# A change to a kernel

A Trainium2 kernel in raw Bass. Each change is traced through the code before it is run; then its result is given, and at the end why.

## The inputs

From the reference program:

~~~python
D_MODEL = 1024
BATCH = 1
SEQ = 1024
DEPTH = 2
N_META = 16
N_MIXERS = 2
N_CONV_LAYERS = (DEPTH + 1) // 2
N_GLA_LAYERS = DEPTH // 2
DN_ALPHA = (2 * DEPTH) ** 0.25
DN_BETA = (8 * DEPTH) ** -0.25
LN_EPS = 1e-5
RMS_EPS = 1e-6
CONV_CH = D_MODEL
CONV_TAPS = 31
CONV_IN = 3 * CONV_CH
GLA_HEADS = 4
GLA_DK = D_MODEL // 2
GLA_DV = D_MODEL
GLA_HK = GLA_DK // GLA_HEADS
GLA_HV = GLA_DV // GLA_HEADS
GLA_GATE_RANK = 16
GLA_TAU = 16.0
GLA_CHUNK = 64
GLA_IN = 2 * GLA_DK + 2 * GLA_DV + GLA_GATE_RANK
DEPTH_2 = 1
D_PLE = 256
D_MIX = D_MODEL
ATTN_HEADS = 8
HEAD_DIM = 64
D_ATTN = ATTN_HEADS * HEAD_DIM
POOL_WINDOWS = (2, 4, 8, 16)
POOL_GROUPS = len(POOL_WINDOWS)
D_POOL = D_MIX - D_ATTN
POOL_CH = D_POOL // POOL_GROUPS
D_IN = 3 * D_ATTN + ATTN_HEADS + D_POOL
D_FF = int(math.ceil(8 * D_MODEL / 3 / 256) * 256)
Q_BLOCK = 128
_drawn_inputs = setup_inputs
def setup_inputs(seed=0):
    out = dict(first_inputs(seed))
    for name, value in second_inputs(seed + 1).items():
        if name != "x":
            out[name + "_2"] = value
    return out
def setup_inputs(seed=0):
    import zlib
    import numpy as np
    out = dict(_drawn_inputs(seed))
    spreads = {}
    factors = {'conv_b_in': 8.0,
     'conv_b_dw': 8.0,
     'conv_norm_g': 8.0,
     'conv_norm_b': 8.0,
     'gla_b_a': 8.0,
     'gla_norm_g': 25.161,
     'g_ple_2': 3.591,
     'conv_b_out': 2.79}
    for name, (base, spread) in spreads.items():
        noise = np.random.default_rng([zlib.crc32(name.encode()), seed]).standard_normal(out[name].shape)
        drawn = base * np.exp(spread * noise) if base else spread * noise
        out[name] = __import__('jax').numpy.asarray(drawn.astype(out[name].dtype))
    for name, factor in factors.items():
        out[name] = (out[name] * factor).astype(out[name].dtype)
    return out
~~~

## The kernel

This version passes the check below. Parts that the changes do not touch are left out, as marked.

~~~python
from contextlib import ExitStack
import concourse.bass as bass
from concourse import mybir
ALU = mybir.AluOpType
ACT = mybir.ActivationFunctionType
F32 = mybir.dt.float32
F32R = mybir.dt.float32r
I32 = mybir.dt.int32
P = 128
D = 1024
SEQ = 1024
META = 16
T = META + SEQ
KT = D // P
NX = SEQ // P
HALF = 512
TAPS = 31
SIDE_TAPS = 7
PAD = TAPS - 1
ALPHA = 4 ** 0.25
LN_EPS = 1e-5
RMS_EPS = 1e-6
UNIT = 256
GH, GK, GV = 4, 128, 256
TAU = 16.0
# ... lines 26 to 46 stand in the diff
    def step(self, eng, ins):
        self.n += 1
        ins.then_inc(self.sem, 1)
        eng.wait_ge(self.sem, self.n)
def after(eng, sem, value, base=0):
    if value > 0:
        eng.wait_ge(sem, base + value)
def hybrid_block(nc, I, out):
    ctx = ExitStack()
    with ctx:
        base = (nc.sbuf_base + 31) // 32 * 32
        def at(name, shape, off, dt=F32):
            return nc.alloc_sbuf_tensor_at(name, shape, dt, offset=base + off)
        def sem(name):
            return ctx.enter_context(nc.semaphore(name))
        C0 = 0
        A0 = 3200
        A1 = A0 + KT * T * 4
        S0 = A0 + 2 * KT * T * 4
        SLOT = 2 * KT * UNIT * 4
        W0 = S0 + 3 * SLOT
        O0 = W0 + 16384
        Z0 = O0 + KT * T * 4
# ... lines 70 to 80 left out
        raw = at("raw", [P, KT, UNIT], W0)
        raw_z = at("raw_z", [P, KT, UNIT], Z0 + KT * (T + PAD) * 4)
        SLOTS = [S0, S0 + SLOT, S0 + 2 * SLOT, Z0, Z0 + SLOT, W0]
        wh = [at(f"wh{s}", [P, KT, UNIT], o, F32R) for s, o in enumerate(SLOTS)]
        wl = [at(f"wl{s}", [P, KT, UNIT], o + SLOT // 2, F32R) for s, o in enumerate(SLOTS)]
        wh_rows, wl_rows = [[w[:].rearrange("p k n -> p (k n)").rearrange("p (f n) -> p f n", f=2) for w in part] for part in (wh, wl)]
# ... lines 87 to 145 left out
        mix_t = at("mix_t", [P, KT, SEQ], A0)
        mo_raw = at("mo_raw", [P, KT, D], S0)
        mo_h = at("mo_h", [P, KT, D], Z0, F32R)
        mo_l_pool, mo_l_v6 = at("mo_l_pool", [P, 4, D], S0 + 2 * SLOT, F32R), at("mo_l_v6", [P, NX, 4, P], W0, F32R)
        B0 = A0 + KT * SEQ * 4
        scaled7 = [at(f"scaled7_{s}", [P, D], B0 + s * 4096) for s in range(2)]
        normed7 = [at(f"normed7_{s}", [P, D], B0 + 8192 + s * 4096) for s in range(2)]
        rows7 = [at(f"rows7_{s}", [P, D], B0 + 16384 + s * 4096) for s in range(2)]
        raw_f = at("raw_f", [P, KT, UNIT], B0 + 24576)
# ... lines 155 to 174 stand in the diff
        sq9e = at("sq9e", [P, D], O0 + 16384)
        PS = ctx.enter_context(nc.psum_tensor("PS", [P, 8, 512], F32))
        def banks(b, n, cols=None):
            return PS[:, b:b + n, :].rearrange("p b n -> p (b n)")[:, 0:cols or n * 512]
        def blocks(b):
            return PS[:, b:b + 2, :].rearrange("p b (q n) -> p (b q) n", n=P)
        h1_rows = nc.dram_tensor("h1_rows", (SEQ, D), F32, kind="Internal").ap()
        h2_rows = nc.dram_tensor("h2_rows", (SEQ, D), F32, kind="Internal").ap()
        h3_rows = nc.dram_tensor("h3_rows", (SEQ, D), F32, kind="Internal").ap()
# ... lines 184 to 190 left out
        def unit_src(w, col):
            return w[:, col:col + UNIT].rearrange("(k p) n -> p k n", p=P)
        raw_ready, unit_hi, unit_ready = sem("raw_ready"), sem("unit_hi"), sem("unit_ready")
        turned, part_hi, part_lo = sem("turned"), sem("part_hi"), sem("part_lo")
        H1, N5, N7 = 9, 18, 26
        dense_done, dense_left = sem("dense_done"), sem("dense_left")
        row_var, row_std = sem("row_var"), sem("row_std")
# ... lines 198 to 204 stand in the diff
        ROWS5, ROWS7, ROWS9 = 48, 112, 176
        H1_OUT, H2_OUT, H3_OUT, OUT = [32, 48, 48], [32, 48], [96, 112], [160, 176]
        dve_own, act_own, pool_own = Chain(sem("dve_own")), Chain(sem("act_own")), Chain(sem("pool_own"))
        raw_z_ready, raw_f_ready = sem("raw_z_ready"), sem("raw_f_ready")
        def raw_of(u):
# ... lines 210 to 214 left out
        def load_rows(sp, u, w, q):
            buf, ready, _ = raw_of(u)
            sp.dma_start(buf[:].rearrange("p k n -> p (k n)").rearrange("p (f n) -> p f n", f=2),
                         w[q * UNIT:(q + 1) * UNIT, :].rearrange("(f p) n -> p f n", p=P)).then_inc(ready, 16)
        def load_unit(sp, u):
            buf, ready, units = raw_of(u)
            if u != units[0]:
                sp.wait_ge(unit_ready, units[units.index(u) - 1] + 1)
            if u < 8:
                for s in range(2):
                    sp.dma_start(raw[:, :, s * P:(s + 1) * P], I["conv_w_in"][0][:, u * P + s * D:u * P + s * D + P]
                                       .rearrange("(k p) n -> p k n", p=P)).then_inc(raw_ready, 16)
                return
            if u < U_CO:
                src = unit_src(I["conv_w_in"][0], 2 * D + (u - 8) * UNIT)
# ... lines 230 to 232 left out
            elif u in U_GO:
                load_rows(sp, u, I["gla_w_out"][0], U_GO.index(u))
                return
            elif u < U_AQK:
                src = unit_src(I["gla_w_in"][0], (u - U_GQK if u < U_GR else U_GR - U_GQK + U_R.index(u)) * UNIT)
            elif u < U_AU:
                src = unit_src(I["w_in_2"][0], (u - U_AQK) * UNIT)
            elif u < U_AV:
                src = unit_src(I["w_in_2"][0], 3 * HALF + AH + (u - U_AU) * UNIT)
# ... lines 242 to 254 stand in the diff
            return 16 * (units.index(u) + 1 + (min(u + 1, 8) if u not in U_Z + U_F else 0))
        def unit_high(act, u, slot):
            buf, ready, _ = raw_of(u)
            act.wait_ge(ready, raw_count(u))
            nc.scalar.copy(wh[slot][:], buf[:]).then_inc(unit_hi, 1)
        def unit_low(pool, u, slot):
            pool.wait_ge(unit_hi, u + 1)
            nc.gpsimd.tensor_tensor(wl[slot][:], raw_of(u)[0][:], wh[slot][:].bitcast(F32), ALU.subtract).then_inc(unit_ready, 1)
        def split_unit(pool, u, slot):
            buf, ready, _ = raw_of(u)
            pool.wait_ge(ready, raw_count(u))
            nc.gpsimd.tensor_copy(wh[slot][:], buf[:]).then_inc(unit_hi, 1)
            unit_low(pool, u, slot)
        def split_unit_fast(dve, u, slot):
            buf, ready, _ = raw_of(u)
            dve.wait_ge(ready, raw_count(u))
            nc.vector.tensor_copy(wh[slot][:], buf[:]).then_inc(unit_hi, 1)
            dve.wait_ge(unit_hi, u + 1)
            nc.vector.tensor_tensor(wl[slot][:], buf[:], wh[slot][:].bitcast(F32), ALU.subtract).then_inc(unit_ready, 1)
        def products(terms, chunks, out_of):
            for n, (sh, sl, mh, ml) in enumerate(terms):
                for m, (s, x) in enumerate(((sh, mh), (sh, ml), (sl, mh))):
                    for c, (c0, cn) in enumerate(chunks):
                        last = nc.tensor.matmul(out_of(c, cn), s, x[:, c0:c0 + cn], start=n == 0 and m == 0,
                                                stop=n == len(terms) - 1 and m == 2)
            return last
        def channel_part(h, l, t, chunks, c, bank, x=(xh, xl)):
            c0, cn = chunks[c]
            cols = slice(t * P, (t + 1) * P)
            return products([(h[:, k, cols], l[:, k, cols], x[0][:, k, c0:c0 + cn], x[1][:, k, c0:c0 + cn]) for k in range(KT)],
                            [(0, cn)], lambda _, n: PS[:, bank + c, 0:n])
        def channel_tile(h, l, t, chunks, bank, x=(xh, xl)):
            return products([(h[:, k, t * P:(t + 1) * P], l[:, k, t * P:(t + 1) * P], x[0][:, k, :], x[1][:, k, :])
                             for k in range(KT)], chunks, lambda c, cn: PS[:, bank + c, 0:cn])
# ... lines 289 to 291 left out
        def dense_split(act_of, w_of, bank):
            return products([act_of(k) + w_of(k) for k in range(KT)], [(0, HALF), (HALF, HALF)], lambda c, cn: PS[:, bank + c, :])
        def dense_stage(act_of, w_of, bank, first=False, last=False):
            for k in range(KT):
                for half in range(2):
                    ins = nc.tensor.matmul(PS[:, bank + half, :], act_of(k), w_of(k)[:, half * HALF:(half + 1) * HALF],
                                           start=first and k == 0, stop=last and k == KT - 1)
            return ins
# ... lines 300 to 313 left out
        def inputs_sync(sp):
            rows = [(0, TAPS, I["conv_w_dw"][0]), (TAPS, 1, I["conv_b_dw"]), (TAPS + 1, 1, I["conv_norm_g"]),
# ... lines 316 to 318 left out
            for t, (c0, n) in enumerate(TILES):
                after(sp, turned, t - 3)
                src = meta_rows if t == 0 else row_tile(x_rows, t - 1)
# ... lines 322 to 370 left out
        def out_of_banks(eng_op, dst, bank, width=352, cols=T):
# ... lines 372 to 374 left out
        VEC_TAPS = TAPS - SIDE_TAPS
# ... lines 376 to 508 left out
            def low(c):
                c0, cn = CHUNKS4[c]
                dve.wait_ge(gated_hi, c + 1)
                cols = slice(c0, c0 + cn)
                nc.vector.tensor_tensor(xl[:, :, cols], fine(c), xh[:, :, cols].bitcast(F32), ALU.subtract).then_inc(gated_lo, 1)
# ... lines 514 to 549 left out
            def high(c):
                c0, cn = CHUNKS4[c]
                act.wait_ge(conv_gated, c + 1)
                nc.scalar.copy(xh[:, :, c0:c0 + cn], fine(c)).then_inc(gated_hi, 1)
# ... lines 554 to 572 left out
        QK_SLOTS = (4, 1, 0, 1)
# ... lines 574 to 652 left out
            def low(t):
                c0, n = TILES[t]
                dve.wait_ge(part_hi, H1 + t + 1)
                nc.vector.tensor_tensor(xl[:, :, c0:c0 + n], blocks(6)[:, :, 0:n],
                                        xh[:, :, c0:c0 + n].bitcast(F32), ALU.subtract).then_inc(part_lo, 1)
# ... lines 658 to 673 left out
            def high(t):
                c0, n = TILES[t]
                act.wait_ge(turned, H1 + t + 1)
                nc.scalar.copy(xh[:, :, c0:c0 + n], blocks(6)[:, :, 0:n]).then_inc(part_hi, 1)
# ... lines 678 to 832 left out
        R_STEPS = 3 * KT
# ... lines 834 to 975 left out
        def gla_vector(dve):
# ... lines 977 to 993 left out
            def exponents(c, g):
# ... lines 995 to 997 left out
                for l in GROUPS[g]:
# ... lines 999 to 1002 left out
                    last = nc.vector.tensor_tensor(e[:, :, 1, :], x[:, :, 1, :], ref, ALU.subtract)
# ... lines 1004 to 1017 left out
            for c in range(len(TILES)):
# ... lines 1019 to 1040 left out
                if c < NX:
# ... lines 1042 to 1045 left out
                    else:
                        dve.wait_ge(o_done, c)
                        for h in range(GH):
                            last = nc.vector.scalar_tensor_tensor(out=state[:, h, :], in0=state[:, h, :],
# ... lines 1050 to 1057 left out
        def gla_pool(pool):
            for c, (c0, n) in enumerate(TILES):
# ... lines 1060 to 1065 left out
                for g, group in enumerate(GROUPS):
                    pool.wait_ge(arg_exp, 2 * (c - 1) + g + 1)
                    for l in group:
                        e, ql, kl = head_blocks(level_arg(l), l), head_blocks(q, l), head_blocks(k, l)
                        nc.gpsimd.tensor_tensor(e[:, :, :, 0, :], e[:, :, :, 0, :], kl[:, :, :, 0, :], ALU.mult)
                        last = nc.gpsimd.tensor_tensor(e[:, :, :, 1, :], e[:, :, :, 1, :], ql[:, :, :, 1, :], ALU.mult)
# ... lines 1072 to 1203 left out
            def high(j):
                act.wait_ge(turned, N5 + j + 1)
                nc.scalar.copy(xh[:, :, j * P:(j + 1) * P], blocks(6)).then_inc(part_hi, 1)
# ... lines 1207 to 1225 left out
            def low(j):
                cols = slice(j * P, (j + 1) * P)
                dve.wait_ge(part_hi, N5 + j + 1)
                nc.vector.tensor_tensor(xl[:, :, cols], blocks(6), xh[:, :, cols].bitcast(F32), ALU.subtract).then_inc(part_lo, 1)
# ... lines 1230 to 1366 left out
        w_high, w_low, x_high, x_low = (sem(s) for s in ("w_high", "w_low", "x_high", "x_low"))
# ... lines 1368 to 1377 left out
        def step(s):
            turn, h = divmod(s, AH)
            return NX - 1 - turn, turn, h
# ... lines 1381 to 1675 left out
        (ff_tile, y7_std, h3_done, h3_std, n7_done) = (
            sem(s) for s in ("ff_tile", "y7_std", "h3_done", "h3_std", "n7_done"))
# ... lines 1678 to 1707 left out
        def mix_out_tensor(pe):
# ... lines 1709 to 1712 left out
            def mix_products(q, e, halves=(0, 1)):
                for k in range(4 * e, 4 * e + 4):
                    for m in range(3):
                        for half in halves:
                            ins = mix_product(q, e, k, m, half)
# ... lines 1718 to 1742 left out
            part = lambda t, c: channel_part(wh[0], wl[0], t, CHUNKS2, c, 2 * t, (xh7, xl7))
# ... lines 1744 to 1755 left out
        def mix_out_scalar(act):
            def high(j):
                act.wait_ge(turned, N7 + j + 1)
                nc.scalar.copy(xh7[:, :, block_cols(row_of(j))], blocks(6)).then_inc(part_hi, 1)
# ... lines 1760 to 1786 left out
        def mix_out_vector(dve):
# ... lines 1788 to 1792 left out
            def low(j):
                cols = block_cols(row_of(j))
                dve.wait_ge(part_hi, N7 + j + 1)
                nc.vector.tensor_tensor(xl7[:, :, cols], blocks(6), xh7[:, :, cols].bitcast(F32), ALU.subtract)\
                    .then_inc(part_lo, 1)
            for j in range(NX):
# ... lines 1799 to 1802 left out
                nc.vector.scalar_tensor_tensor(out=y[:], in0=banks(half_bank(j, 1), 2), scalar=mix_ss[:, j, 1:2], in1=y[:],
                                               op0=ALU.mult, op1=ALU.add).then_inc(dense_left, 1)
# ... lines 1805 to 1810 left out
                nc.vector.tensor_tensor(x[:], x[:], y[:], ALU.add).then_inc(h3_done, 1)
# ... lines 1812 to 1814 left out
                dve_own.step(dve, nc.vector.reciprocal(stat[:, 18:19], stat[:, 17:18]))
                nc.vector.scalar_tensor_tensor(out=normed7[j % 2][:], in0=rows7[j % 2][:], scalar=stat[:, 18:19],
                                               in1=gain7[1][:], op0=ALU.mult, op1=ALU.mult).then_inc(n7_done, 1)
                if j == 1:
                    inverses(NX - 1, NX)
            low(NX - 2)
            low(NX - 1)
# ... lines 1822 to 1953 stand in the diff
                sp.dma_start(rows9[s][:], row_tile(h3_rows, s)).then_inc(rows_in[s], 16)
            for j in range(NX):
                s = j % 2
                if j + 2 < NX:
                    sp.wait_ge(h4_done, j + 1)
                    sp.dma_start(rows9[s][:], row_tile(h3_rows, j + 2)).then_inc(rows_in[s], 16)
                sp.wait_ge(out_ready, j + 1)
                sp.dma_start(row_tile(out[0], j), out_row[s][:]).then_inc(rows_out[s], 16)
            for s in range(2):
# ... lines 1963 to 1970 stand in the diff
                                               ident[:])
            last.then_inc(p_turned, 1)
        def final_tensor(pe):
            def embed(j):
                after(pe, e_n, j)
                for k in range(2):
                    for half in range(2):
                        last = nc.tensor.matmul(PS[:, 6 + half, :], p_t[:, k, j * P:(j + 1) * P],
                                                w_ple_proj[:, k, half * HALF:(half + 1) * HALF], start=k == 0, stop=k == 1)
                last.then_inc(e_done, 1)
            def turn(j):
                pe.wait_ge(h4_done, j + 1)
                after(pe, act9_lo, j)
# ... lines 1984 to 1999 stand in the diff
                    turn(j + 1)
# ... lines 2001 to 2017 stand in the diff
            def high(j):
                act.wait_ge(h4_turned, j + 1)
                after(act, dense_done, j - 1, Y9)
                nc.scalar.copy(act9h[j % 2][:], blocks(4)).then_inc(act9_hi, 1)
            def embed_norm(j):
                act.wait_ge(e_done, j + 1)
                act_own.step(act, nc.scalar.activation(sq9e[:], banks(6, 2), ACT.Square, accum_out=stat[:, 3:4]))
# ... lines 2025 to 2030 left out
            for j in range(NX):
# ... lines 2032 to 2035 left out
                act.wait_ge(dense_done, Y9 + j + 1)
# ... lines 2037 to 2040 left out
        def final_vector(dve):
# ... lines 2042 to 2057 left out
            def low(j):
                dve.wait_ge(act9_hi, j + 1)
                nc.vector.tensor_tensor(act9l[j % 2][:], blocks(4), act9h[j % 2][:].bitcast(F32), ALU.subtract).then_inc(act9_lo, 1)
# ... lines 2061 to 2079 left out
        def _(sp):
# ... lines 2081 to 2091 left out
        def _(pe):
# ... lines 2093 to 2106 left out
        def _(act):
# ... lines 2108 to 2169 left out
~~~

## The check

Each version is built for the chip and then run in the instruction-level simulator with its race detector on. The run must end, and the outputs must be finite and agree with the reference within bounds. A version can fail by a data race, a semaphore race, a deadlock, NaN or inf, wrong values, a read of memory that it has not written, or a refusal by the build. The simulator fills memory that was never written with NaN and refuses most reads of bytes that still belong to an earlier tile.

## Change 1, to the kernel above

~~~diff
--- before.py
+++ after.py
@@ -26,21 +26,17 @@
 RANK = 16
 LEVELS = 7
 AH, AD = 8, 64
-FGROUPS = 11
+FPAIRS = 22
 MASKED = 1e30
 BIG = 3e38
 TILES = [(0, META)] + [(META + P * j, P) for j in range(NX)]
 CHUNKS3 = [(0, 352), (352, 352), (704, 336)]
 CHUNKS4 = [(0, 176), (176, 176), (352, 352), (704, 336)]
 CHUNKS2 = [(0, 512), (512, 512)]
-U_CONV, U_CO, U_GQK, U_GV, U_GR, U_AQK, U_AU, U_AV, U_FFN, U_END = 0, 12, 16, 20, 24, 32, 36, 38, 40, 73
+U_CONV, U_CO, U_GQK, U_GV, U_GR, U_AQK, U_AU, U_AV, U_FFN, U_END = 0, 12, 16, 20, 24, 32, 36, 38, 40, 42
 U_R, U_GO = (U_GR, U_GR + 1, U_GR + 2, U_GR + 4), (U_GR + 3, U_GR + 5, U_GR + 6, U_GR + 7)
 U_Z = (U_CO + 1, U_CO + 3, U_GQK, U_GQK + 1, U_GO[0], U_GO[1], U_GO[3])
 U_F = (U_FFN, U_FFN + 1)
-def u_gate(g):
-    return U_FFN if g == 0 else U_FFN + 2 + 3 * (g - 1)
-def u_down(g):
-    return U_FFN + 4 + 3 * g if g < FGROUPS - 1 else U_END - 1
 class Chain:
     def __init__(self, sem):
         self.sem, self.n = sem, 0
@@ -155,20 +151,26 @@
         gain7 = [at(f"gain7_{s}", [P, D], Z0 + 32768 + s * 4096) for s in range(2)]
         xh7 = at("xh7", [P, KT, SEQ], O0, F32R)
         xl7 = at("xl7", [P, KT, SEQ], A0, F32R)
-        ffh = [at(f"ffh{b}", [P, 2, SEQ], B0 + b * 16384, F32R) for b in range(2)]
-        ffl = [at(f"ffl{b}", [P, 2, SEQ], B0 + b * 16384 + 8192, F32R) for b in range(2)]
         ff_acc = at("ff_acc", [P, NX, D], Z0)
-        ff_silu = at("ff_silu", [P, 2, SEQ], Z0 + 32768)
-        ff_prod = [at(f"ff_prod{t}", [P, SEQ], W0 + 8192 + t * 4096) for t in range(2)]
-        ple_raw = at("ple_raw", [P, KT, D], O0)
-        ple_h, ple_l = at("ple_h", [P, KT, D], S0 + SLOT, F32R), at("ple_l", [P, KT, D], A0, F32R)
-        p_stage = at("p_stage", [P, NX, 2 * P], Z0 + 32768)
-        p_t = at("p_t", [P, 2, SEQ], W0 + 8192)
+        scratch = at("scratch", [P, 4, HALF], Z0 + 32768)
+        ffh, ffl = at("ffh", [P, SEQ], W0 + 8192, F32R), at("ffl", [P, SEQ], W0 + 12288, F32R)
+        dn_raw = at("dn_raw", [P, D], S0)
+        dnh, dnl = at("dnh", [P, D], S0 + 4096, F32R), at("dnl", [P, D], S0 + 8192, F32R)
+        ring4 = [at(f"ring4_{n}", [P, 4, P], S0 + 12288 + 2048 * n, F32R) for n in range(2)]
+        SUM_AT = {1: S0 + 2 * SLOT, 2: B0 + 16384, 3: B0, 4: S0 + SLOT}
+        sum_h = {n: at(f"sum{n}_h", [P, 4, HALF], o, F32R) for n, o in SUM_AT.items()}
+        sum_l = {n: at(f"sum{n}_l", [P, 4, HALF], o + 8192, F32R) for n, o in SUM_AT.items()}
+        sum_f = {n: at(f"sum{n}_f", [P, 4, HALF], o + 8192) for n, o in SUM_AT.items()}
+        ple_raw = [at("ple_raw0", [P, 4, D], B0 + 16384), at("ple_raw1", [P, 4, D], S0 + 2 * SLOT)]
+        ple_h = [at("ple_h0", [P, 4, D], B0, F32R), at("ple_h1", [P, 4, D], S0 + SLOT, F32R)]
+        ple_l = [at("ple_l0", [P, 4, D], B0 + 16384, F32R), at("ple_l1", [P, 4, D], S0 + 2 * SLOT, F32R)]
+        p_stage = at("p_stage", [P, KT, D], O0)
+        p_t = at("p_t", [P, 2, SEQ], Z0 + 32768)
         w_ple_proj = at("w_ple_proj", [P, 2, D], W0)
-        gain9 = [at(f"gain9_{s}", [P, D], B0 + 16384 + s * 4096) for s in range(2)]
-        rows9 = [at(f"rows9_{s}", [P, D], B0 + 24576 + s * 4096) for s in range(2)]
-        act9h = [at(f"act9h_{s}", [P, KT, P], S0 + s * 8192, F32R) for s in range(2)]
-        act9l = [at(f"act9l_{s}", [P, KT, P], S0 + 4096 + s * 8192, F32R) for s in range(2)]
+        gain9 = [at(f"gain9_{s}", [P, D], A0 + s * 4096) for s in range(2)]
+        rows9 = [at(f"rows9_{s}", [P, D], A0 + 8192 + s * 4096) for s in range(2)]
+        act9h = [at(f"act9h_{s}", [P, KT, P], A0 + 16384 + s * 8192, F32R) for s in range(2)]
+        act9l = [at(f"act9l_{s}", [P, KT, P], A0 + 20480 + s * 8192, F32R) for s in range(2)]
         out_row = [at(f"out_row{s}", [P, D], O0 + s * 4096) for s in range(2)]
         e_row = at("e_row", [P, D], O0 + 8192)
         sq9 = at("sq9", [P, D], O0 + 12288)
@@ -198,7 +200,7 @@
         Y5, Y7, Y9 = 9, 17, 25
         matrix_in, gain_in = sem("matrix_in"), sem("gain_in")
         matrix_hi, matrix_lo = sem("matrix_hi"), sem("matrix_lo")
-        M9 = 0
+        M9 = 4
         W9 = 16
         G5, G6, G7, G9 = 48, 96, 160, 192
         rows_in, rows_out = [sem(f"rows_in{s}") for s in range(3)], [sem(f"rows_out{s}") for s in range(3)]
@@ -242,13 +244,7 @@
             elif u < U_FFN:
                 src = unit_src(I["w_in_2"][0], 2 * HALF + (u - U_AV) * UNIT)
             else:
-                n = u - U_FFN - 2
-                if u == U_END - 1 or (n >= 0 and n % 3 == 2):
-                    g = FGROUPS - 1 if u == U_END - 1 else n // 3
-                    load_rows(sp, u, I["w_ffn_down_2"][0], g)
-                    return
-                g, up = (0, u - U_FFN) if n < 0 else (1 + n // 3, n % 3)
-                src = unit_src(I["w_ffn_up_2" if up else "w_ffn_gate_2"][0], g * UNIT)
+                src = unit_src(I["w_ffn_up_2" if u > U_FFN else "w_ffn_gate_2"][0], 0)
             sp.dma_start(buf[:], src).then_inc(ready, 16)
         def raw_count(u):
             units = raw_of(u)[2]
@@ -1822,132 +1818,351 @@
         def mix_out_pool(pool):
             for j in (1, 3):
                 unit_low(pool, U_FFN + j // 2, j // 2)
-        (gate_left, up_left, ff_hi, ff_lo, dn_tile, dn_left, acc_zero) = (
-            sem(s) for s in ("gate_left", "up_left", "ff_hi", "ff_lo", "dn_tile", "dn_left", "acc_zero"))
+        (silu_done, combined, ff_hi, ff_lo, dn_tile, dn_left, sum_made) = (
+            sem(s) for s in ("silu_done", "combined", "ff_hi", "ff_lo", "dn_tile", "dn_left", "sum_made"))
         HALVES = 2 * NX
+        OPS0, PROD0, SILU0, COMB0, TERM0 = U_FFN + 2, 4, 2, 2, sum(2 * g + 4 for g in range(4)) + NX
+        DN0 = NX
+        OP_SLOT = (0, 1, 2, 3, 4, 0, 1)
+        def ring(o):
+            n = OP_SLOT[o]
+            if n == 4:
+                return ring4[0][:], ring4[1][:]
+            return tuple(x[:, n, HALF:].rearrange("p (k n) -> p k n", k=4) for x in (xh7, xl7))
+        B11, B12, B21, B22 = (raw[:, 4 * k:4 * k + 4, n * P:(n + 1) * P] for k in range(2) for n in range(2))
+        OP_AT = (B11, B11, B21, B11, B12, B22, B21)
+        def act_part(k, n):
+            return tuple(x[:, 4 * k:4 * k + 4, n * HALF:(n + 1) * HALF] for x in (xh7, xl7))
+        ACT_OF = (lambda: act_part(0, 0), lambda: (sum_h[2], sum_l[2]), lambda: act_part(1, 0), lambda: (sum_h[1], sum_l[1]),
+                  lambda: (sum_h[3], sum_l[3]), lambda: (sum_h[4], sum_l[4]), lambda: act_part(1, 1))
+        OP_BANK = (0, 1, 0, 2, 3, 4, 5)
+        def dn_place(n, by_rows=False):
+            return divmod(n, 2) if by_rows else (n % NX, n // NX)
+        def op_ready(i, o):
+            return i * 7 + (OPS0 + o + 1)
+        def prod_done(i, o):
+            return i * 7 + (PROD0 + o + 1)
+        def silu_at(i, n):
+            return i * 3 + (SILU0 + n)
+        def comb_at(i, n):
+            return i * 9 + (COMB0 + n)
         def ffn_sync(sp):
+            def load_pair(q):
+                for n, name in enumerate(("w_ffn_gate_2", "w_ffn_up_2")):
+                    sp.dma_start(raw[:, :, n * P:(n + 1) * P], I[name][0][:, q * P:(q + 1) * P].rearrange("(k p) n -> p k n", p=P))\
+                        .then_inc(raw_ready, 16)
+            def load_down(q):
+                sp.dma_start(dn_raw[:], I["w_ffn_down_2"][0][q * P:(q + 1) * P, :]).then_inc(raw_f_ready, 16)
             sp.wait_ge(dense_done, Y7 + NX)
-            for u in range(U_FFN + 2, U_END):
-                load_unit(sp, u)
+            load_pair(2)
+            sp.wait_ge(ff_tile, 2)
+            load_down(0)
+            for q in range(1, FPAIRS):
+                sp.wait_ge(w_low, DN0 + 2 * q)
+                load_down(q)
+                if 2 <= q < FPAIRS - 1:
+                    sp.wait_ge(unit_ready, op_ready(q - 2, 6))
+                    load_pair(q + 1)
+        RAW0 = raw_count(U_AV + 1)
+        DN_RAW0 = 32
+        def pair_raw(i):
+            return i * 32 + (RAW0 + 32)
         def ffn_pool(pool):
-            pool.wait_ge(dense_done, Y7 + NX)
-            nc.gpsimd.memset(ff_acc[:], 0.0).then_inc(acc_zero, 1)
-            for g in range(1, FGROUPS):
-                pool.wait_ge(ff_tile, g * 4 - 2)
-                split_unit(pool, u_gate(g), 0)
-                pool.wait_ge(ff_tile, g * 4)
-                split_unit(pool, u_gate(g) + 1, 1)
-                after(pool, dn_tile, (g - 1) * HALVES)
-                split_unit(pool, u_down(g - 1), 2)
-            pool.wait_ge(ff_tile, 4 * FGROUPS)
-            split_unit(pool, u_down(FGROUPS - 1), 0)
-            for q in range(2, 4):
+            def term(i, n, out, a, b, op):
+                nc.gpsimd.tensor_tensor(out, a, b, op).then_inc(pool_own.sem, 1)
+            def term_at(i, n):
+                return i * 4 + (TERM0 + n)
+            def low(i, o):
+                pool.wait_ge(unit_hi, op_ready(i, o))
+                hi, lo = ring(o)
+                nc.gpsimd.tensor_tensor(lo, OP_AT[o], hi.bitcast(F32), ALU.subtract).then_inc(unit_ready, 1)
+            def down_low(count, half):
+                pool.wait_ge(w_high, count)
+                cols = slice(half * HALF, (half + 1) * HALF)
+                nc.gpsimd.tensor_tensor(dnl[:, cols], dn_raw[:, cols], dnh[:, cols].bitcast(F32), ALU.subtract).then_inc(w_low, 1)
+            def first_operands(i):
+                pool.wait_ge(raw_ready, pair_raw(i))
+                term(i, 1, B12, B22, B12, ALU.subtract)
+                low(i, 0)
+                pool.wait_ge(pool_own.sem, term_at(i, 1))
+                pool.wait_ge(unit_ready, op_ready(i, 0))
+                term(i, 2, B11, B12, B11, ALU.add)
+                pool.wait_ge(pool_own.sem, term_at(i, 2))
+                low(i, 1)
+            def body(i, last=False):
+                low(i, 2)
+                pool.wait_ge(unit_ready, op_ready(i, 2))
+                term(i, 3, B21, B21, B11, ALU.subtract)
+                pool.wait_ge(pool_own.sem, term_at(i, 3))
+                term(i, 4, B11, B22, B11, ALU.subtract)
+                pool.wait_ge(pool_own.sem, term_at(i, 4))
+                for o in range(3, 7):
+                    low(i, o)
+                down_low(i * 2 + (DN0 + 5), 0)
+                if not last:
+                    first_operands(i + 1)
+                down_low(i * 2 + (DN0 + 6), 1)
+            down_low(DN0 + 1, 0)
+            down_low(DN0 + 2, 1)
+            first_operands(0)
+            down_low(DN0 + 3, 0)
+            down_low(DN0 + 4, 1)
+            body(0)
+            with pool.Fori(0, FPAIRS - 4) as r:
+                body(r + 1)
+            body(FPAIRS - 3, True)
+            for q in range(4):
                 ple_low(pool, nc.gpsimd, q).then_inc(matrix_lo, 1)
         def ffn_tensor(pe):
-            def gate_up(g, gate_unit):
-                x = (xh7, xl7)
-                tile = lambda slot, t, bank: channel_tile(wh[slot], wl[slot], t, CHUNKS2, bank, x).then_inc(ff_tile, 1)
-                first = isinstance(g, int)
-                if not first:
-                    pe.wait_ge(unit_ready, gate_unit + 1)
-                    pe.wait_ge(up_left, g * 2)
-                    tile(0, 0, 0)
-                    pe.wait_ge(gate_left, g * 2)
-                    tile(0, 1, 2)
-                pe.wait_ge(unit_ready, gate_unit + 2)
-                if not first:
-                    pe.wait_ge(up_left, g * 2 - 1)
-                tile(1, 0, 4)
-                pe.wait_ge(gate_left, g * 2 + 1)
-                tile(1, 1, 0)
-            def down(g, b, down_unit, slot=2):
-                pe.wait_ge(unit_ready, down_unit + 1)
-                pe.wait_ge(ff_lo, g * 2 + 2)
-                for j in range(NX):
-                    cols = slice(j * P, (j + 1) * P)
-                    for half in range(2):
-                        pe.wait_ge(dn_left, g * HALVES + (2 * j + half + 1))
-                        n = slice(half * HALF, (half + 1) * HALF)
-                        products([(ffh[b][:, f, cols], ffl[b][:, f, cols], wh_rows[slot][:, f, n], wl_rows[slot][:, f, n]) for f in range(2)],
-                                 [(0, HALF)], lambda c, cn: PS[:, 6 + half, :]).then_inc(dn_tile, 1)
-            gate_up(0, u_gate(0))
-            with pe.Fori(0, FGROUPS // 2) as i:
-                gate_up(i * 2 + 1, i * 6 + u_gate(1))
-                down(i * 2, 0, i * 6 + u_down(0))
-                gate_up(i * 2 + 2, i * 6 + u_gate(2))
-                down(i * 2 + 1, 1, i * 6 + u_down(1))
+            def classic(slot, t, bank):
+                channel_tile(wh[slot], wl[slot], t, CHUNKS2, bank, (xh7, xl7)).then_inc(ff_tile, 1)
+            def down(p, n, by_rows=False):
+                j, half = dn_place(n, by_rows)
+                pe.wait_ge(w_low, p * 2 + (DN0 + half + 1))
+                pe.wait_ge(ff_lo, p * 2 + (1 + j // 4))
+                pe.wait_ge(dn_left, p * HALVES + (n + 1))
+                cols, rows = slice(half * HALF, (half + 1) * HALF), slice(j * P, (j + 1) * P)
+                products([(ffh[:, rows], ffl[:, rows], dnh[:, cols], dnl[:, cols])], [(0, HALF)],
+                         lambda c, cn: PS[:, 6 + n % 2, :]).then_inc(dn_tile, 1)
+            def half_product(o, part):
+                (sh, sl), (mh, ml) = ring(o), ACT_OF[o]()
+                for k in range(2 * part, 2 * part + 2):
+                    for m, (s, x) in enumerate(((sh, mh), (sh, ml), (sl, mh))):
+                        ins = nc.tensor.matmul(PS[:, OP_BANK[o], :], s[:, k, :], x[:, k, :], start=k == 0 and m == 0,
+                                               stop=k == 3 and m == 2)
+                return ins
+            def body(i, first=False):
+                n = 0
+                for o, (before, behind) in enumerate(((0, 1), (1, 1), (1, 2), (1, 2), (2, 0), (1, 1), (2, 1))):
+                    pe.wait_ge(unit_ready, op_ready(i, o))
+                    if o == 2:
+                        pe.wait_ge(silu_done, silu_at(i, 1))
+                    elif not first:
+                        pe.wait_ge(combined, comb_at(i - 1, {0: 1, 1: 2, 3: 4, 4: 5, 5: 6, 6: 8}[o]))
+                    if first and o in (1, 3, 4, 5):
+                        pe.wait_ge(matrix_lo, {1: 3, 3: 3, 4: 3, 5: 4}[o])
+                    half_product(o, 0)
+                    for _ in range(before):
+                        down(i + 1, n)
+                        n += 1
+                    half_product(o, 1).then_inc(ff_tile, 1)
+                    for _ in range(behind):
+                        down(i + 1, n)
+                        n += 1
+            pe.wait_ge(unit_ready, U_FFN + 2)
+            classic(1, 0, 4)
+            pe.wait_ge(silu_done, 1)
+            classic(1, 1, 0)
+            for n in range(HALVES):
+                down(0, n)
+            pe.wait_ge(combined, 2)
+            pe.wait_ge(silu_done, 2)
+            body(0, True)
+            with pe.Fori(0, FPAIRS - 4) as r:
+                body(r + 1)
+            body(FPAIRS - 3)
             turn_p(pe)
-            down(FGROUPS - 1, 0, u_down(FGROUPS - 1), 0)
+            for n in range(HALVES):
+                down(FPAIRS - 1, n, True)
+        A_, B_, C_, D_ = (scratch[:, n, :] for n in range(4))
+        def pair_part(q):
+            return scratch[:].rearrange("p (c e) n -> p e c n", e=2)[:, 1 - q]
         def ffn_scalar(act):
-            def group(g, b):
-                for t in range(2):
-                    act.wait_ge(ff_tile, g * 4 + t + 1)
-                    nc.scalar.activation(ff_silu[:, t, :], banks(2 * t, 2), ACT.Silu).then_inc(gate_left, 1)
-                for t in range(2):
-                    act.wait_ge(up_left, g * 2 + t + 1)
-                    nc.scalar.copy(ffh[b][:, t, :], ff_prod[t][:]).then_inc(ff_hi, 1)
-            for s in range(2):
-                act.wait_ge(rows_out[s], H3_OUT[s] + 64)
-            group(0, 0)
-            with act.Fori(0, FGROUPS // 2) as i:
-                group(i * 2 + 1, 1)
-                group(i * 2 + 2, 0)
-            act.wait_ge(matrix_in, W9 + 16)
-            for q in range(4):
-                if q == 2:
-                    act.wait_ge(dn_tile, (FGROUPS - 1) * HALVES)
-                nc.scalar.copy(ple_h[:, 2 * q:2 * q + 2, :], ple_raw[:, 2 * q:2 * q + 2, :]).then_inc(matrix_hi, 1)
+            def sum_high(n, count):
+                act.wait_ge(sum_made, count)
+                nc.scalar.copy(sum_h[n][:], sum_f[n][:]).then_inc(matrix_hi, 1)
+            def high(i, o):
+                nc.scalar.copy(ring(o)[0], OP_AT[o]).then_inc(unit_hi, 1)
+            def down_high(p, half):
+                act.wait_ge(raw_f_ready, p * 16 + (DN_RAW0 + 16))
+                cols = slice(half * HALF, (half + 1) * HALF)
+                nc.scalar.copy(dnh[:, cols], dn_raw[:, cols]).then_inc(w_high, 1)
+            def ff_high(p, half, src, need):
+                act.wait_ge(combined, need)
+                act.wait_ge(dn_tile, p * HALVES)
+                nc.scalar.copy(ffh[:, half * HALF:(half + 1) * HALF], src).then_inc(ff_hi, 1)
+            def body(i, last=False):
+                act.wait_ge(ff_tile, prod_done(i, 0))
+                act.wait_ge(ff_lo, i * 2 + 3)
+                nc.scalar.copy(A_, PS[:, 0, :]).then_inc(silu_done, 1)
+                high(i, 2)
+                if isinstance(i, int) and i == 0:
+                    sum_high(4, 4)
+                act.wait_ge(pool_own.sem, i * 4 + (TERM0 + 4))
+                for o in range(3, 7):
+                    if o == 6:
+                        act.wait_ge(ff_tile, prod_done(i, 1))
+                    high(i, o)
+                act.wait_ge(combined, comb_at(i, 1))
+                nc.scalar.activation(D_, D_, ACT.Silu).then_inc(silu_done, 1)
+                act.wait_ge(dn_tile, i * HALVES + (HALVES + NX))
+                down_high(i + 2, 0)
+                if last:
+                    ple_high(act, 0)
+                else:
+                    act.wait_ge(raw_ready, pair_raw(i + 1))
+                    act.wait_ge(ff_tile, prod_done(i, 5))
+                    high(i + 1, 0)
+                ff_high(i + 2, 0, A_, comb_at(i, 7))
+                if not last:
+                    act.wait_ge(pool_own.sem, i * 4 + (TERM0 + 6))
+                    act.wait_ge(ff_tile, prod_done(i, 6))
+                    high(i + 1, 1)
+                act.wait_ge(combined, comb_at(i, 8))
+                nc.scalar.activation(B_, B_, ACT.Silu).then_inc(silu_done, 1)
+                ff_high(i + 2, 1, C_, comb_at(i, 9))
+                down_high(i + 2, 1)
+            sum_high(1, 1)
+            sum_high(3, 2)
+            for t in range(2):
+                act.wait_ge(ff_tile, t + 1)
+                nc.scalar.activation(pair_part(t), PS[:, 2 * t:2 * t + 2, :], ACT.Silu).then_inc(silu_done, 1)
+            for half in range(2):
+                down_high(0, half)
+            sum_high(2, 3)
+            act.wait_ge(combined, 1)
+            nc.scalar.copy(ffh[:].rearrange("p (c n) -> p c n", c=2), pair_part(0)).then_inc(ff_hi, 2)
+            act.wait_ge(raw_ready, pair_raw(0))
+            act.wait_ge(ff_tile, PROD0)
+            act.wait_ge(matrix_lo, 2)
+            high(0, 0)
+            act.wait_ge(pool_own.sem, TERM0 + 2)
+            high(0, 1)
+            act.wait_ge(dn_tile, NX)
+            down_high(1, 0)
+            ff_high(1, 0, A_, COMB0)
+            ff_high(1, 1, C_, COMB0)
+            down_high(1, 1)
+            body(0)
+            with act.Fori(0, FPAIRS - 4) as r:
+                body(r + 1)
+            body(FPAIRS - 3, True)
+            ple_high(act, 1)
+        def ple_high(act, n):
+            if n == 0:
+                act.wait_ge(raw_f_ready, DN_RAW0 + 16 * (FPAIRS + 1))
+            else:
+                act.wait_ge(matrix_in, W9 + 16)
+            act.wait_ge(ff_tile, prod_done(FPAIRS - 3, 4 + n))
+            for q in range(2):
+                rows = slice(2 * q, 2 * q + 2)
+                nc.scalar.copy(ple_h[n][:, rows, :], ple_raw[n][:, rows, :]).then_inc(matrix_hi, 1)
         def ple_low(eng, ops, q):
             eng.wait_ge(matrix_hi, M9 + q + 1)
-            rows = slice(2 * q, 2 * q + 2)
-            return ops.tensor_tensor(ple_l[:, rows, :], ple_raw[:, rows, :], ple_h[:, rows, :].bitcast(F32), ALU.subtract)
+            n, rows = q // 2, slice(2 * (q % 2), 2 * (q % 2) + 2)
+            return ops.tensor_tensor(ple_l[n][:, rows, :], ple_raw[n][:, rows, :], ple_h[n][:, rows, :].bitcast(F32), ALU.subtract)
         def ffn_vector(dve):
             nc.vector.memset(stat[:, 88:89], 0.0).then_inc(dn_left, 2)
-            def product(g, t):
-                dve.wait_ge(ff_tile, g * 4 + t + 3)
-                dve.wait_ge(gate_left, g * 2 + t + 1)
-                if not isinstance(g, int):
-                    dve.wait_ge(ff_lo, g * 2 + t - 1)
-                nc.vector.tensor_tensor(ff_prod[t][:], ff_silu[:, t, :], banks(4 * (1 - t), 2), ALU.mult).then_inc(up_left, 1)
-            def low(g, b, t):
-                dve.wait_ge(ff_hi, g * 2 + t + 1)
-                nc.vector.tensor_tensor(ffl[b][:, t, :], ff_prod[t][:], ffh[b][:, t, :].bitcast(F32), ALU.subtract).then_inc(ff_lo, 1)
-            def add_down(g, first, last):
-                for q in range(first, last):
-                    j, half = divmod(q, 2)
-                    dve.wait_ge(dn_tile, g * HALVES + q + 1)
+            def sum_begin(n, x, y, op):
+                nc.vector.tensor_tensor(sum_f[n][:], x[0], y[0].bitcast(F32), op).then_inc(sum_made, 1)
+            def sum_rest(n, count, x, y, op):
+                dve.wait_ge(matrix_hi, count)
+                f = sum_f[n][:]
+                dve_own.step(dve, nc.vector.tensor_tensor(f, f, sum_h[n][:].bitcast(F32), ALU.subtract))
+                dve_own.step(dve, nc.vector.tensor_tensor(f, f, x[1], ALU.add))
+                nc.vector.tensor_tensor(sum_l[n][:], f, y[1].bitcast(F32), op).then_inc(matrix_lo, 1)
+            def f32(x):
+                return tuple(a.bitcast(F32) for a in x)
+            def of_sum(n):
+                return sum_h[n][:], sum_l[n][:]
+            def product(t):
+                dve.wait_ge(ff_tile, t + 3)
+                dve.wait_ge(silu_done, t + 1)
+                x = pair_part(t)
+                nc.vector.tensor_tensor(x, x, PS[:, 4 * (1 - t):4 * (1 - t) + 2, :], ALU.mult).then_inc(combined, 1)
+            def add_down(p, first, last, by_rows=False):
+                for n in range(first, last):
+                    j, half = dn_place(n, by_rows)
+                    dve.wait_ge(dn_tile, p * HALVES + (n + 1))
                     x = ff_acc[:, j, half * HALF:(half + 1) * HALF]
-                    nc.vector.tensor_tensor(x, x, PS[:, 6 + half, :], ALU.add).then_inc(dn_left, 1)
-            def group(g, b, before):
-                product(g, 0)
-                low(g, b, 0)
-                product(g, 1)
-                add_down(before, 0, 3)
-                low(g, b, 1)
-                add_down(before, 3, HALVES)
-            for t in range(2):
-                product(0, t)
-                low(0, 0, t)
-            dve.wait_ge(acc_zero, 1)
-            with dve.Fori(0, FGROUPS // 2) as i:
-                group(i * 2 + 1, 1, i * 2)
-                group(i * 2 + 2, 0, i * 2 + 1)
-            for q in range(2):
-                ple_low(dve, nc.vector, q).then_inc(matrix_lo, 1)
-            add_down(FGROUPS - 1, 0, HALVES)
+                    if isinstance(p, int) and p == 0:
+                        ins = nc.vector.tensor_copy(x, PS[:, 6 + n % 2, :])
+                    else:
+                        ins = nc.vector.tensor_tensor(x, x, PS[:, 6 + n % 2, :], ALU.add)
+                    ins.then_inc(dn_left, 1)
+            def combine(i, n, out, x, y, op=ALU.add):
+                nc.vector.tensor_tensor(out, x, y, op).then_inc(combined, 1)
+            def ff_low(p, half, src):
+                dve.wait_ge(ff_hi, p * 2 + (half + 1))
+                cols = slice(half * HALF, (half + 1) * HALF)
+                nc.vector.tensor_tensor(ffl[:, cols], src, ffh[:, cols].bitcast(F32), ALU.subtract).then_inc(ff_lo, 1)
+            def body(i):
+                first = isinstance(i, int) and i == 0
+                p = i + 1
+                if first:
+                    sum_begin(4, f32(act_part(1, 0)), of_sum(2), ALU.subtract)
+                add_down(p, 0, 4)
+                dve.wait_ge(silu_done, silu_at(i, 1))
+                dve.wait_ge(ff_tile, prod_done(i, 2))
+                combine(i, 1, D_, A_, PS[:, 0, :])
+                combine(i, 2, A_, A_, PS[:, 1, :])
+                if first:
+                    sum_rest(4, 4, f32(act_part(1, 0)), of_sum(2), ALU.subtract)
+                add_down(p, 4, 11)
+                dve.wait_ge(ff_tile, prod_done(i, 4))
+                dve.wait_ge(combined, comb_at(i, 2))
+                combine(i, 3, B_, A_, PS[:, 3, :])
+                combine(i, 4, A_, A_, PS[:, 2, :])
+                dve.wait_ge(combined, comb_at(i, 4))
+                combine(i, 5, C_, A_, PS[:, 3, :])
+                add_down(p, 11, 13)
+                dve.wait_ge(ff_tile, prod_done(i, 5))
+                dve.wait_ge(combined, comb_at(i, 5))
+                combine(i, 6, A_, A_, PS[:, 4, :])
+                dve.wait_ge(silu_done, silu_at(i, 2))
+                dve.wait_ge(combined, comb_at(i, 6))
+                combine(i, 7, A_, A_, D_, ALU.mult)
+                add_down(p, 13, HALVES)
+                dve.wait_ge(ff_tile, prod_done(i, 6))
+                combine(i, 8, B_, B_, PS[:, 5, :])
+                ff_low(i + 2, 0, A_)
+                dve.wait_ge(silu_done, silu_at(i, 3))
+                combine(i, 9, C_, C_, B_, ALU.mult)
+                dve.wait_ge(combined, comb_at(i, 9))
+                ff_low(i + 2, 1, C_)
+            x21, x22, x11 = f32(act_part(0, 1)), act_part(1, 1), act_part(0, 0)
+            sum_begin(1, x21, x22, ALU.add)
+            sum_begin(3, f32(x11), act_part(0, 1), ALU.subtract)
+            sum_rest(1, 1, x21, x22, ALU.add)
+            sum_rest(3, 2, f32(x11), act_part(0, 1), ALU.subtract)
+            for s in range(2):
+                dve.wait_ge(rows_out[s], H3_OUT[s] + 64)
+            dve.wait_ge(unit_ready, U_FFN + 2)
+            dve.wait_ge(matrix_lo, 1)
+            sum_begin(2, f32(of_sum(1)), x11, ALU.subtract)
+            product(0)
+            sum_rest(2, 3, f32(of_sum(1)), x11, ALU.subtract)
+            dve.wait_ge(ff_hi, 2)
+            nc.vector.tensor_tensor(ffl[:].rearrange("p (c n) -> p c n", c=2), pair_part(0),
+                                    ffh[:].rearrange("p (c n) -> p c n", c=2).bitcast(F32), ALU.subtract).then_inc(ff_lo, 2)
+            product(1)
+            add_down(0, 0, HALVES)
+            ff_low(1, 0, A_)
+            ff_low(1, 1, C_)
+            dve.wait_ge(matrix_lo, 3)
+            body(0)
+            with dve.Fori(0, FPAIRS - 4) as r:
+                body(r + 1)
+            body(FPAIRS - 3)
+            add_down(FPAIRS - 1, 0, HALVES, True)
         p_in = sem("p_in")
         (p_turned, p_ready, ff_std, ff_n, h4_done, h4_turned, act9_hi, act9_lo) = (
             sem(s) for s in ("p_turned", "p_ready", "ff_std", "ff_n", "h4_done", "h4_turned", "act9_hi", "act9_lo"))
         (e_done, e_std, e_n, gated9, out_ready) = (
             sem(s) for s in ("e_done", "e_std", "e_n", "gated9", "out_ready"))
         def final_sync(sp):
-            sp.wait_ge(ff_tile, 4 * FGROUPS)
-            sp.wait_ge(up_left, 2 * FGROUPS)
-            sp.dma_start(p_stage[:], I["p_2"][0, 0].rearrange("(j p) n -> p j n", p=P)).then_inc(p_in, 16)
-            sp.dma_start(ple_raw[:], I["w_ple_gate_2"][0].rearrange("(k p) n -> p k n", p=P)).then_inc(matrix_in, 16)
-            sp.wait_ge(unit_ready, U_END)
+            last = FPAIRS - 3
+            w_gate = I["w_ple_gate_2"][0].rearrange("(h k p) n -> h p k n", p=P, h=2)
+            sp.wait_ge(ff_tile, prod_done(last, 1))
+            sp.wait_ge(raw_f_ready, DN_RAW0 + 16 * FPAIRS)
+            sp.dma_start(ple_raw[0][:], w_gate[0]).then_inc(raw_f_ready, 16)
+            sp.wait_ge(ff_tile, prod_done(last, 2))
+            sp.dma_start(p_stage[:, :, 0:2 * P], I["p_2"][0, 0].rearrange("(j p) n -> p j n", p=P)).then_inc(p_in, 16)
+            sp.wait_ge(unit_ready, op_ready(last, 6))
             sp.dma_start(w_ple_proj[:], I["w_ple_proj_2"][0].rearrange("(k p) n -> p k n", p=P)).then_inc(gain_in, 16)
-            sp.wait_ge(dn_tile, (FGROUPS - 1) * HALVES)
+            sp.wait_ge(ff_tile, prod_done(last, 3))
+            sp.dma_start(ple_raw[1][:], w_gate[1]).then_inc(matrix_in, 16)
+            sp.wait_ge(ff_tile, prod_done(last, 6))
             for s, name in enumerate(("g_ffn_post_2", "g_ple_2")):
                 sp.dma_start(gain9[s][:], bcast_row(I[name][0], D)).then_inc(gain_in, 16)
             for s in range(2):
@@ -1963,8 +2178,7 @@
                 sp.wait_ge(rows_out[s], OUT[s] + 64)
         def turn_p(pe):
             pe.wait_ge(p_in, 16)
-            pe.wait_ge(up_left, 2 * FGROUPS)
-            pe.wait_ge(gate_left, 2 * FGROUPS)
+            pe.wait_ge(combined, comb_at(FPAIRS - 3, 5))
             for k in range(2):
                 for j in range(NX):
                     last = nc.tensor.transpose(PS[:, 2 * k + j // 4, (j % 4) * P:(j % 4 + 1) * P], p_stage[:, j, k * P:(k + 1) * P],
@@ -1984,16 +2198,16 @@
                 turn_row(ff_acc[:, j, :], P, 4).then_inc(h4_turned, 1)
             pe.wait_ge(gain_in, G9 + 48)
             pe.wait_ge(p_ready, 1)
-            pe.wait_ge(dn_left, 2 + FGROUPS * HALVES)
+            pe.wait_ge(dn_left, 2 + FPAIRS * HALVES)
             embed(0)
             turn(0)
             pe.wait_ge(matrix_lo, M9 + 4)
             pe.wait_ge(act9_hi, 1)
-            dense_stage(lambda k: act9h[0][:, k, :], lambda k: ple_h[:, k, :], 0, first=True)
-            dense_stage(lambda k: act9h[0][:, k, :], lambda k: ple_l[:, k, :], 0)
+            dense_stage(lambda k: act9h[0][:, k, :], lambda k: ple_h[k // 4][:, k % 4, :], 0, first=True)
+            dense_stage(lambda k: act9h[0][:, k, :], lambda k: ple_l[k // 4][:, k % 4, :], 0)
             turn(1)
             pe.wait_ge(act9_lo, 1)
-            dense_stage(lambda k: act9l[0][:, k, :], lambda k: ple_h[:, k, :], 0, last=True).then_inc(dense_done, 1)
+            dense_stage(lambda k: act9l[0][:, k, :], lambda k: ple_h[k // 4][:, k % 4, :], 0, last=True).then_inc(dense_done, 1)
             embed(1)
             for j in range(1, NX):
                 if j + 1 < NX:
@@ -2001,17 +2215,17 @@
                 pe.wait_ge(act9_lo, j + 1)
                 after(pe, dense_left, j - 1, Y9)
                 s = j % 2
-                dense_split(lambda k: (act9h[s][:, k, :], act9l[s][:, k, :]), lambda k: (ple_h[:, k, :], ple_l[:, k, :]), 2 * s)\
+                dense_split(lambda k: (act9h[s][:, k, :], act9l[s][:, k, :]), lambda k: (ple_h[k // 4][:, k % 4, :], ple_l[k // 4][:, k % 4, :]), 2 * s)\
                     .then_inc(dense_done, 1)
                 if j + 1 < NX:
                     embed(j + 1)
         def final_scalar(act):
             act.wait_ge(p_turned, 1)
-            act.wait_ge(ff_lo, 2 * FGROUPS)
+            act.wait_ge(ff_lo, 2 * FPAIRS)
             nc.scalar.copy(p_t[:].rearrange("p k t -> p (k t)"), banks(0, 4)).then_inc(p_ready, 1)
             act.wait_ge(matrix_lo, M9 + 4)
             def ff_norm(j):
-                act.wait_ge(dn_left, 2 + (FGROUPS - 1) * HALVES + 2 * j + 2)
+                act.wait_ge(dn_left, 2 + (FPAIRS - 1) * HALVES + 2 * j + 2)
                 after(act, ff_n, j)
                 act_own.step(act, nc.scalar.activation(sq9[:], ff_acc[:, j, :], ACT.Square, accum_out=stat[:, 0:1]))
                 nc.scalar.activation(stat[:, 1:2], stat[:, 0:1], ACT.Sqrt, scale=1 / D, bias=RMS_EPS).then_inc(ff_std, 1)
~~~

### Trace

1. The hunks, in order:
 - Constants: `FPAIRS = 22`, `U_END = 42`, and the FFN unit helpers go.
 - Buffers: `scratch` (Z0+32768), `ffh/ffl` (W0+8192), `dn_raw/dnh/dnl/ring4` (S0), four sums, and moved `ple_*`, `p_stage`, `p_t`, `gain9`, `rows9`, `act9*`.
 - `M9` 0 to 4, and `load_unit`'s last branch.
 - All FFN streams: a seven-product scheme, banks 0-5, down products in 6/7.
 - Final loads, `turn_p` and the final waits.

2. Algebra. With gate columns B11/B21 and up columns B12/B22, write G1,G2,V1,V2 for B11,B21,B12,B22. The pool terms give B12=V2-V1, B11=V2-V1+G1, B21=G2-G1-V2+V1, B11=V1-G1. The sums are sum1=X12+X22, sum2=sum1-X11, sum3=X11-X12, sum4=X21-sum2. D_=P0+P2 is G1X11+G2X21. A_=P0+P1+P3+P5 collapses to V1X11+V2X21. C_=P0+P1+P3+P4 gives V1X12+V2X22. B_=P0+P1+P4+P6 gives G1X12+G2X22. Silu is applied to D_ and B_, the gates. `OP_BANK` puts P4 in bank 3, P3 in 2, P5 in 4 and P6 in 5, as the combines read them.

3. Semaphore bases. `ff_tile` is 4 before body(0), so PROD0=4. `silu_done` is 2 and gains 3 a body; `combined` is 2 and gains 9. `unit_ready` starts at 42, with 7 a body. At i=19, `prod_done(19,6)`=144=4+20*7. `matrix_hi` receives 4 sums then 4 gate pieces, so M9=4 fits. TERM0=36 and DN0=8 depend on hidden earlier increments; the deciding lines are left out.

4. Raw buffer. `load_pair(q+1)` waits for `op_ready(q-2,6)`; q=2 loads pair 3 after body 0's last low part, and q=20 loads pair 21 after `op_ready(18,6)`. Term 2 overwrites B11: is the high part of op 0 read? Pool waits `unit_ready` of op 0, which followed `unit_hi`. Term 4 overwrites B11 after low(1), and the wait on op 2's `unit_ready` covers it. The Trainium skill's GPSIMD engine reference warns that consecutive Pool instructions do not synchronise cores; every dependent term here also has a wait.

5. Ring slots. Op 5 reuses slot 0 after Act's wait on product 0, op 6 slot 1 after product 1, next op 0 after product 5, and next op 1 after product 6. Slots 0-3 lie in `xh7[:,0:4,512:]`, which is X12. Could X12 still be needed? Classic tiles read it until `ff_tile` 4, and sums 1 and 3 until `matrix_lo` 2; Act waits for both before `high(0, 0)`. Op 6 reads k rows 4-7, disjoint.

6. Sum buffers. Sum1 at S0+32768 covers `mo_l_pool`, whose matmuls ended before DVE's last row. Sum2 spans `rows7` and `raw_f`; DVE waits `rows_out` and `unit_ready` 42 first. Sum3 spans `scaled7` and `normed7`; `low(NX-1)` waited for the turned rows. Sum4 covers the up weights, used until `ff_tile` 4, which `product(1)` waited on. Each in-place update of `f` is stepped through `dve_own`. B0+32768 = A0+65536, below S0 = A0+66560. Any engine other than DVE using `scaled7` is hidden.

7. PSUM reuse. Op 0 waits comb 1 of the previous body (last bank 0 reader), op 1 comb 2, op 3 comb 4, op 4 comb 5, op 5 comb 6, op 6 comb 8. Op 2 waits for Act's copy of P0. The down bank `6 + n % 2` waits `dn_left` n+1 beyond 16p; seeded with 2, that means add n-2 is done. Different banks do not collide by the Trainium skill's PSUM page.

8. Progress of a middle trip. Downs issued by PE by the ends of ops 0-6 number 1,3,6,9,11,13,16. DVE adds 0-3 before product 2; four downs precede its completion. Adds 4-10 need n=10, issued inside op 4. Adds 11-12 need n=12, just after product 5. Combine 7 needs only Act's D_ silu, after which adds 13-15 run, and n=15 needs add 13. Act's `ff_high(i+2,0)` waits all 16 downs, available without it. DVE publishes combine 8 before `ff_low`, so Act can silu B_. No cycle appears.

9. Scratch lifetime. Act's copy into A_ in body i waits `ff_lo` 2i+3, exactly `ff_low(i+1,0)`. C_ is rewritten after the DVE's own `ff_low`, which waited Act's read. Pair 1 via `pair_part(1)` lies in slots 0 and 2, that is A_ and C_, matching `ff_high(1, ...)`. `scratch` replaces `gain7`; Act writes it after `ff_tile` 1, whose tile needs every normalised row.

10. Down weights. `dn_raw` is first loaded after `ff_tile` 2, when slot 0's gate weights are spent. `down_high(i+2,0)` waits `dn_tile` 16i+24, the half-0 products of pair i+1; half 1 follows the wait for 16(i+2). Reload q waits `w_low` 8+2q. At q=21 that is 50, reached after body 18's Pool work, not needing body 19.

11. Accumulator. Pair 0 copies into `ff_acc`, replacing the memset, and all 16 positions are visited. The last pair runs by rows on both sides; n=0 follows all but the previous pair's element (7,1), which is revisited only at n=15.

12. Tail overlays. `ple_raw0` replaces sum2 after product 1, `ple_raw1` sum1 after product 3. `ple_h0` replaces sum3 after product 4, `ple_h1` sum4 after 5. Does `p_stage` hit live xh7? It takes tokens 0-255 after product 2, when X11 and X21 are spent; the ring and X22 start at token 512. `gain9`, `rows9` and `act9*` replace xl7 after product 6. `p_t` replaces scratch after `ff_lo` 44. `turn_p` writes banks 0-3 after combine 5, their last reader.

13. Tail counts. `raw_f_ready` ends at 32+16*23, which Act awaits in `ple_high(0)`; its load depends on products 0-1 only. `matrix_in` reaches 32, `gain_in` gains 48, `matrix_lo` reaches 8. The in-place `ple_l` write uses the same pattern as its input.

14. Nothing printed fails. The riskiest access is the ring laid over X12, closed by Act's waits `ff_tile, PROD0` and `matrix_lo, 2`. The remaining doubt is TERM0 and the hidden users of overlaid regions. The forecast is a pass.

Verdict before the run: it passes the check (chance of passing: 82 in 100).

### Result

The version passed the check. It also gave the right result on a Trainium2 chip.

## Why change 1 passed

A near version failed with a semaphore race:

~~~text
SemaphoreRace: Activation (I-12677) waits for semaphore $110 matrix_in >= 32, which can be met by SP (I-577) (incremented it to 32) and also by SP (I-583) (incremented it to 48): on hardware the wait may pass after either.
~~~

From that version to this one:

~~~diff
--- before.py
+++ after.py
@@ -1868,6 +1868,4 @@
         def pair_raw(i):
             return i * 32 + (RAW0 + 32)
-        def down_raw(i):
-            return i * 16 + (DN_RAW0 + 48)
         def ffn_pool(pool):
             def term(i, n, out, a, b, op):
@@ -2042,5 +2040,8 @@
             ple_high(act, 1)
         def ple_high(act, n):
-            act.wait_ge(matrix_in, W9 + 16 * (n + 1))
+            if n == 0:
+                act.wait_ge(raw_f_ready, DN_RAW0 + 16 * (FPAIRS + 1))
+            else:
+                act.wait_ge(matrix_in, W9 + 16)
             act.wait_ge(ff_tile, prod_done(FPAIRS - 3, 4 + n))
             for q in range(2):
@@ -2154,5 +2155,6 @@
             w_gate = I["w_ple_gate_2"][0].rearrange("(h k p) n -> h p k n", p=P, h=2)
             sp.wait_ge(ff_tile, prod_done(last, 1))
-            sp.dma_start(ple_raw[0][:], w_gate[0]).then_inc(matrix_in, 16)
+            sp.wait_ge(raw_f_ready, DN_RAW0 + 16 * FPAIRS)
+            sp.dma_start(ple_raw[0][:], w_gate[0]).then_inc(raw_f_ready, 16)
             sp.wait_ge(ff_tile, prod_done(last, 2))
             sp.dma_start(p_stage[:, :, 0:2 * P], I["p_2"][0, 0].rearrange("(j p) n -> p j n", p=P)).then_inc(p_in, 16)
~~~

The easiest place to break is the load of `ple_raw[0]`, which Activation must see complete before `ple_high(act, 0)` copies it.

In the near version this load incremented `matrix_in`, and Activation waited for `W9 + 16 * (n + 1)`, which is 32 for n = 0. The `ple_raw[1]` load raised `matrix_in` to 48. It was issued after waits on `ff_tile` and `unit_ready`, which say nothing about the first load having landed. The message names that wait (I-12677) and the two SP increments, I-577 to 32 and I-583 to 48. The Trainium skill's DMA page gives the same rule: with two DMAs in flight on one semaphore, the later one's engine completions can fill the count early.

Now `ple_raw[0]` increments `raw_f_ready`, and Activation waits for 32 + 16·23 = 400. Only `ple_raw[1]` raises `matrix_in` in these lines, from 16 to 32.

Sharing `raw_f_ready` could have moved the same fault to `down_high` for pair 21, which waits for 384. `sp.wait_ge(raw_f_ready, DN_RAW0 + 16 * FPAIRS)` makes SP wait for 384 before it issues the new load, so no increment towards 400 can meet that wait. The earlier down loads are separated by `sp.wait_ge(w_low, DN0 + 2 * q)`.

The trace in hindsight. The forecast was right, but no step tested whether two DMA loads could satisfy one wait. Steps 2 and 4 to 12 close the algebra, overlays, banks and progress, and their numbers recount.

Step 13 reached the deciding load and computed 32+16*23 = 400 correctly. It is false where it says "its load depends on products 0-1 only": the load also waits for `raw_f_ready` 384, hence for the last down load, which SP issues after `w_low` 50. That omitted wait is what keeps the semaphore safe.

Step 3 left the bases TERM0 = 36 and DN0 = 8 to hidden lines, and step 6 left other users of `scaled7` there. The simulator pass settles these for the checker. The chip's right result shows no harm in the run made.

To carry over. When a kernel change splits one load into two DMAs, check, for each wait on their semaphore that does not count the later DMA, that the later DMA is issued only after that wait or after the increments it counts are complete. When a load moves to another semaphore, repeat the check against that semaphore's existing waits.
